# A change to a kernel

A Trainium2 kernel in Tile. Each change is traced through the code before it is run; then its result is given, and at the end why.

## The inputs

From the reference program:

~~~python
D_MODEL = 1024
BATCH = 1
SEQ = 1024
DEPTH = 2
N_MEM = 256
D_MIX = D_MODEL
GROUP_WIDTH = D_MIX // 4
HEAD_DIM = 64
N_HEADS = GROUP_WIDTH // HEAD_DIM
RET_QK_DIM = HEAD_DIM // 2
RET_CHUNK = 128
RW_DECAY_LORA = 64
RW_A_LORA = 64
RW_GATE_LORA = 128
RW_DECAY_SCALE = math.exp(-0.5)
RW_GN_EPS = 64e-5
SSM_STATE = 128
SSM_GROUPS = 2
SSM_CONV = 4
SSM_CHUNK = 128
SSM_XBC = GROUP_WIDTH + 2 * SSM_GROUPS * SSM_STATE
DSA_KV_DIM = HEAD_DIM
IDX_HEADS = 4
IDX_DIM = 32
DSA_TOPK_MAX = 256
DSA_QBLOCK = 128
X_HEADS = 4
X_HEAD_DIM = D_MODEL // X_HEADS
D_FF = 2816
FFN_CONV = 3
ROPE_THETA = 10000.0
NORM_EPS = 1e-6
RET_SPLITS = (N_HEADS * RET_QK_DIM, N_HEADS * RET_QK_DIM, GROUP_WIDTH, GROUP_WIDTH)
RW_SPLITS = (GROUP_WIDTH, GROUP_WIDTH, GROUP_WIDTH, RW_DECAY_LORA, RW_A_LORA, RW_GATE_LORA)
SSM_SPLITS = (GROUP_WIDTH, SSM_XBC, N_HEADS)
DSA_SPLITS = (GROUP_WIDTH, DSA_KV_DIM, DSA_KV_DIM, IDX_HEADS * IDX_DIM, IDX_DIM, IDX_HEADS)
N_IN = sum(GROUP_COLS)
~~~

The reference program's inputs, by name, type and shape:

~~~text
x: float32 [1, 1024, 1024]
mem: float32 [1, 256, 1024]
norm_mix: float32 [2, 1024]
w_in: float32 [2, 1024, 3368]
rwkv_mu: float32 [2, 1024]
rwkv_w0: float32 [2, 256]
rwkv_w2: float32 [2, 64, 256]
rwkv_a0: float32 [2, 256]
rwkv_a2: float32 [2, 64, 256]
rwkv_g2: float32 [2, 128, 256]
rwkv_k_k: float32 [2, 256]
rwkv_k_a: float32 [2, 256]
rwkv_r_k: float32 [2, 4, 64]
rwkv_ln_w: float32 [2, 256]
rwkv_ln_b: float32 [2, 256]
ssm_conv_w: float32 [2, 4, 768]
ssm_conv_b: float32 [2, 768]
ssm_dt_bias: float32 [2, 4]
ssm_a_log: float32 [2, 4]
ssm_d: float32 [2, 4]
ssm_norm: float32 [2, 256]
idx_k_norm: float32 [2, 32]
w_out: float32 [2, 1024, 1024]
norm_cross: float32 [2, 1024]
norm_mem: float32 [2, 1024]
wq_x: float32 [2, 1024, 1024]
wk_x: float32 [2, 1024, 1024]
wv_x: float32 [2, 1024, 1024]
wo_x: float32 [2, 1024, 1024]
norm_ffn: float32 [2, 1024]
w_up: float32 [2, 1024, 5632]
ffn_conv_w: float32 [2, 3, 2816]
ffn_conv_b: float32 [2, 2816]
w_down: float32 [2, 2816, 1024]
norm_final: float32 [1024]
~~~

## The kernel

This version passes the check below. Parts that the changes do not touch are left out, as marked.

~~~python
import math
from contextlib import ExitStack, nullcontext
from itertools import chain, islice
import numpy as np
import concourse.bass as bass
import concourse.tile as tile
from concourse import mybir
F32 = mybir.dt.float32
F32R = mybir.dt.float32r
BF16 = mybir.dt.bfloat16
I32 = mybir.dt.int32
AF = mybir.ActivationFunctionType
OP = mybir.AluOpType
AX = mybir.AxisListType
PSUM = bass.MemoryType.PSUM
DRAM = bass.MemoryType.DRAM
D = 1024
T = 1024
TH = 512
L = 2
NMEM = 256
FF = 2816
KC = D // 128
NF = FF // 128
EPS = 1e-6
RW_C = math.exp(-0.5)
NTOK = 328
TOPK = 256
MP = 8 * 16 * 129
GROUPS = [4, 4, 4, 5, 5]
MO_ORDER = [2, 3, 6, 7, 4, 5, 0, 1]
MO_SPLIT = 5
URGENT = 3000
PRE, AHEAD = 7, 2
RATE = 100, 100
# ... lines 36 to 62 left out
J = {"rw": 0, "ds": 8, "rt": 12, "ss": 16}
VEC = {}
def _vec_layout():
    at = 0
    for name, n in [("nmix", 8), ("ncross", 8), ("nffn", 8), ("nmem", 8), ("mu", 8), ("w0", 2),
                    ("a0", 2), ("kk", 2), ("ka", 2), ("rk", 2), ("lnw", 2), ("lnb", 2), ("cw", 24),
                    ("cb", 6), ("d", 2), ("sn", 2), ("ikg", 1), ("ikgs", 1), ("fcw", 66),
                    ("fcb", 22), ("dtb", 4), ("alog", 4), ("fin", 8)]:
        VEC[name] = at
        at += n
    return at
NV = _vec_layout()
# ... lines 75 to 77 left out
    def angle(half):
        inv = np.float32(10000.0) ** (-np.arange(half, dtype=np.float32) / np.float32(half))
        return (pos[:, None] * inv.astype(np.float32)[None, :]).astype(np.float32).astype(np.float64)
# ... lines 81 to 121 left out
def prep(inp):
# ... lines 123 to 125 left out
    def slabs(w, cols):
        o = np.empty((L, len(cols), 128, KC, len(cols[0])), np.float32)
        for l in range(L):
            for j, cc in enumerate(cols):
                o[l, j] = w[l][:, cc].reshape(KC, 128, len(cc)).transpose(1, 0, 2)
        return o.reshape(L, len(cols), 128, -1)
# ... lines 132 to 151 left out
    def put(name, a, tiles_):
        vec[:, :, VEC[name]:VEC[name] + tiles_] = a.reshape(L, tiles_, 128).transpose(0, 2, 1)
# ... lines 154 to 170 left out
    put("ikg", np.tile(ikg, (1, 4)), 1)
    put("ikgs", np.tile(np.concatenate([ikg[:, 16:], ikg[:, :16]], 1), (1, 4)), 1)
# ... lines 173 to 182 left out
TILES = [(e, c, *(slice(64 * i, 64 * i + 64) for i in (e, c, c ^ e))) for e in range(2) for c in range(2)]
class Slab:
    def __init__(self, hi, lo):
        self.parts = hi, lo
    def __getitem__(self, ix):
        return self.parts[ix[1]][(ix[0],) + tuple(ix[2:])]
class K:
    def __init__(self, ctx, tc, a, out, dbg=None):
        self.tc, self.nc, self.a, self.out, self.dbg = tc, tc.nc, a, out, dbg
        pool = lambda name, bufs, **kw: ctx.enter_context(tc.tile_pool(name=name, bufs=bufs, **kw))
        self.cp = pool("cp", 1)
        self.lp = pool("lp", 1)
        self.hp = pool("hp", 8)
# ... lines 196 to 198 left out
        self.ws = pool("ws", 2)
        self.op = pool("op", 1)
        self.pa = pool("pa", 4, space=PSUM)
        self.pt = self.pa
        self.pr = pool("pr", 2, space=PSUM)
# ... lines 204 to 206 left out
        self.setup()
    def hilo(self, hi, lo, src, lo_eng=None):
        self.nc.scalar.copy(hi, src)
        self.lo(lo, src, hi, lo_eng)
    def lo(self, lo, src, hi, eng=None):
        (eng or self.nc.vector).tensor_tensor(out=lo, in0=src, in1=hi.bitcast(F32), op=OP.subtract)
    def mm(self, out, lhsT, rhs, start=True, stop=True):
        self.nc.tensor.matmul(out, lhsT=lhsT, rhs=rhs, start=start, stop=stop)
    def mm3(self, out, wh, wl, xh, xl, start=True, stop=True):
        self.mm(out, wh, xh, start, False)
        self.mm(out, wh, xl, False, False)
        self.mm(out, wl, xh, False, stop)
    def turn(self, out, x):
        self.nc.tensor.transpose(out, x, self.I)
    def slab(self, src, n=1024):
        with self.urgent():
            raw = self.wr.tile([128, 1024], F32, name="wraw", tag="wraw")
            with self.tc.issue_after(self.first.ins) if 0 < len(self.loads) < 4 else nullcontext():
                self.loads.append(self.nc.sync.dma_start(raw[:, :n], src))
            hi = self.ws.tile([128, 1024], F32R, name="whi", tag="whi")
            lo = self.ws.tile([128, 1024], F32R, name="wlo", tag="wlo")
            self.hilo(hi[:, :n], lo[:, :n], raw[:, :n])
        return Slab(hi, lo)
    def after(self, n):
        return self.tc.issue_after(self.loads[n].ins)
    def dram(self, name, shape, dt=F32):
        return self.dp.tile(list(shape), dt, name=name, tag=name)
    def bc(self, ap, n):
        return ap.to_broadcast([ap.shape[0], n])
    def rsq(self, pool, src, n, scale, eps, name, bufs=None):
        r = pool.tile([128, 16], F32, name=name, tag=name, **({"bufs": bufs} if bufs else {}))
        if isinstance(eps, float):
            self.nc.vector.tensor_scalar(r[:, :n], src, scale, eps, op0=OP.mult, op1=OP.add)
        else:
            self.nc.vector.scalar_tensor_tensor(r[:, :n].rearrange("p (a b) -> p a b", b=eps.shape[-1]),
                                                src.rearrange("p (a b) -> p a b", b=eps.shape[-1]), scale,
                                                eps, op0=OP.mult, op1=OP.add)
        self.nc.gpsimd.tensor_tensor(out=r[:, :n], in0=r[:, :n], in1=self.mhalf[:, :n], op=OP.pow)
        return r
    def setup(self):
        nc, a = self.nc, self.a
        self.vec = self.cp.tile([128, L, NV], F32, name="vec")
        nc.scalar.dma_start(self.vec, a["vec"].rearrange("l p n -> p l n"))
        self.x0 = []
        for k in range(KC):
            t = self.hp.tile([128, TH], F32, name="h", tag="h")
# ... lines 253 to 255 left out
        self.mhalf = self.cp.tile([128, 16], F32, name="mhalf")
        nc.vector.memset(self.mhalf, -0.5)
        early = self.op.tile([128, 16], F32, name="xsm", tag="xsm", bufs=2)
        nc.scalar.activation(early, self.mhalf, AF.Exp)
    def setup2(self):
        nc, a = self.nc, self.a
        self.cm = self.cp.tile([128, 7, 128], F32, name="cm")
        nc.sync.dma_start(self.cm, a["cm"])
        self.I = self.cm[:, 0, :]
# ... lines 265 to 268 left out
        self.Ur = self.cp.tile([128, 128], F32R, name="Ur")
        ur = self.op.tile([128, TH], F32, name="nt", tag="tmp", bufs=6)
        nc.sync.dma_start(ur[:, :128], a["ur"])
        nc.scalar.copy(self.Ur, ur[:, :128])
        hb = self.cp.tile([128, L, 4], F32, name="hb")
# ... lines 274 to 276 left out
        self.hka = self.cp.tile([128, L, 2], F32, name="hka")
        self.hkb = self.cp.tile([128, L, 2], F32, name="hkb")
        nc.vector.tensor_scalar(self.hka, self.V("ka", 2), 0.5, None, op0=OP.mult)
        nc.vector.tensor_scalar(self.hkb, self.V("ka", 2), -0.5, 1.0, op0=OP.mult, op1=OP.add)
        an = self.cp.tile([128, L, 4], F32, name="an")
# ... lines 282 to 284 left out
        self.I2 = self.cp.tile([128, 64], F32, name="I2")
        for o in (0, 64):
            nc.gpsimd.tensor_copy(self.I2[o:o + 64], self.cm[o:o + 64, 0, o:o + 64])
        self.causr = self.cp.tile([128, 128], F32R, name="causr")
        nc.scalar.copy(self.causr, self.causal)
    def V(self, name, n=1, l=None, j=0):
        at = VEC[name] + j
        if l is None:
            return self.vec[:, :, at:at + n]
        return self.vec[:, l, at:at + n]
    def sq_acc(self, acc, x, k, eng=None):
        nc = self.nc
        n = x.shape[-1]
        if k == 0:
            nc.scalar.activation(acc, x, AF.Square)
        else:
            s = self.op.tile([128, TH], F32, name="sq", tag="tmp", bufs=6)
            nc.scalar.activation(s[:, :n], x, AF.Square)
            (eng or (nc.vector if k == KC - 1 else nc.gpsimd)).tensor_tensor(out=acc, in0=acc, in1=s[:, :n], op=OP.add)
    def rstd(self, acc, n, nfeat, side=False):
        nt = n // 128
        ss = (self.px.tile([128, 512], F32, name="ss", tag="px") if side
              else self.pt.tile([128, 512], F32, name="ss", tag="acc"))
        for t in range(nt):
            self.mm(ss[:, t:t + 1], acc[:, t * 128:(t + 1) * 128], self.ones)
        return self.rsq(self.op, ss[:, :nt], nt, 1.0 / nfeat, EPS, "rsn", 3)
    def rstd_bc(self, r, n):
        bcp = self.pt.tile([128, 512], F32, name="rbc", tag="acc")
        for t in range(n // 128):
            self.turn(bcp[:, t * 128:(t + 1) * 128], self.bc(r[:, t:t + 1], 128))
        return bcp
    def gained(self, x, gname, l, k, dst=None):
        hl = dst if dst is not None else self.hn.tile([128, 2, TH], F32R, name="hn", tag="hn")
        g = self.V(gname, 1, l, k)
        self.nc.scalar.mul(hl[:, 0, :], x, g)
        self.nc.vector.scalar_tensor_tensor(hl[:, 1, :], x, g, hl[:, 0, :].bitcast(F32), op0=OP.mult, op1=OP.subtract)
        return hl
    def urgent(self):
        return self.tc.high_priority(offset=URGENT)
    def load_h(self, l, hf, own=None):
        src = self.a["xT"][:, hf * TH:(hf + 1) * TH] if l == 0 else self.spill[hf]
        hs = []
        for k in range(KC):
            t = (own or self.hp).tile([128, TH], F32, name="h", tag="h", bufs=KC)
            with nullcontext() if l or own else self.after(8):
                (self.nc.scalar if l else self.nc.sync).dma_start(t, src[k * 128:(k + 1) * 128, :])
            hs.append(t)
        return hs
    def proj(self, l, hf):
# ... lines 334 to 343 left out
        rb = self.op.tile([128, TH + 2], F32, name="rb", tag="gs", bufs=2)[:, :TH]
        late, behind = [], 1 if l or hf else 2
        def evac(ps, dst):
            e = self.op.tile([128, TH], F32, name="pev", tag="tmp", bufs=6)
            nc.vector.tensor_tensor(out=e, in0=ps, in1=rb, op=OP.mult)
            nc.scalar.dma_start(dst, e)
# ... lines 350 to 357 left out
        for item in order:
# ... lines 359 to 364 left out
            for j in js:
                w = self.slab(self.a["win"][l, J[name] + j])
                ps = self.pa.tile([128, TH], F32, name="pacc", tag="acc")
# ... lines 368 to 390 left out
    def proj_tok(self, l, hn, r, dst):
        pss = [(self.pa if t < 2 else self.pt).tile([128, 512], F32, name="ptok", tag="acc")
# ... lines 393 to 401 left out
        for t in range(4):
            e = self.op.tile([128, TH], F32, name="pev", tag="tmp", bufs=6)
            self.nc.scalar.mul(e[:, :NTOK], pss[t][:, :NTOK], r[:, t:t + 1])
            self.nc.scalar.dma_start(dst[t], e[:, :NTOK])
    def memkv_steps(self, l):
        nc = self.nc
        n = NMEM
        ms = [self.ap_.tile([128, 4, n], F32, name="act", tag="act") for _ in range(2)]
# ... lines 410 to 414 left out
        mn = [self.ap_.tile([128, 2, 2, n], F32R, name="act", tag="act") for _ in range(4)]
# ... lines 416 to 418 left out
        if l == 0:
            acc = self.op.tile([128, TH], F32, name="macc", tag="tmp", bufs=6)[:, :n]
            for k in range(KC):
                self.sq_acc(acc, ms[k], k)
            self.rmem = self.lp.tile([128, 16], F32, name="rmem")
            self.rbm = self.lp.tile([128, n], F32, name="rbm")
# ... lines 425 to 430 left out
        for h in range(4):
            for i in range(2):
                w = self.slab(self.a["wk"][l, 2 * h + i])
                ps = self.pa.tile([128, TH], F32, name="pacc", tag="acc")
# ... lines 435 to 437 left out
                e = self.op.tile([128, TH], F32, name="pev", tag="tmp", bufs=6)
# ... lines 439 to 441 left out
            pss = [self.pt.tile([128, TH], F32, name="pacc", tag="acc") for m in range(2)]
# ... lines 443 to 452 left out
            for m in range(2):
                e = self.op.tile([128, TH], F32, name="pev", tag="tmp", bufs=6)
                nc.scalar.mul(e[:, :256], pss[m][:, :256], self.rmem[:, m:m + 1])
                nc.scalar.dma_start(kv[h, :, 512 + m * 256:512 + (m + 1) * 256], e[:, :256])
            yield 2.6
    def add_h(self, hs, o, ps, acc=None, norm=None, cs=slice(0, TH)):
        h = hs[o][:, cs]
        with self.urgent():
            self.nc.vector.tensor_tensor(out=h, in0=ps, in1=h, op=OP.add)
            if acc is not None:
                if norm:
                    norm[0].append(self.gained(h, norm[1], norm[2], o))
                self.sq_acc(acc[:, cs], h, o)
    def dense(self, l, w, xs, hs, acc, norm):
        for ks in (range(MO_SPLIT), range(MO_SPLIT, KC)):
            for o in range(8):
                s = self.slab(self.a[w][l, o, :, ks[0] * 128:(ks[-1] + 1) * 128], len(ks) * 128)
                ps = self.pa.tile([128, TH], F32, name="pacc", tag="acc")
                for i, k in enumerate(ks):
                    self.mm3(ps, s[:, 0, i * 128:(i + 1) * 128], s[:, 1, i * 128:(i + 1) * 128],
                             xs[k][:, 0, :], xs[k][:, 1, :], i == 0, k == ks[-1])
                self.add_h(hs, o, ps, acc if ks[0] else None, norm)
                yield 0.65 * len(ks)
    def newacc(self, own=None):
        return (own or self.op).tile([128, TH], F32, name="acc", tag="acc", bufs=2 if own else 1)
    def load_mo(self, l, hf, ks, own=None):
        for k in ks:
            i, j = MO_ORDER[k] // 2, MO_ORDER[k] % 2
            ts = []
            for n in (j, j + 2) if i == 3 else (j,):
                t = (own or self.op).tile([128, TH], F32, name="nt", tag="tmp", bufs=4 if own else 6)
                last = self.nc.scalar.dma_start(t, self.MO[l, hf][i][n])
                ts.append(t)
            hl = self.hn.tile([128, 2, TH], F32R, name="hn", tag="hn")
# ... lines 487 to 492 left out
    def outer(self, l, hf, own=None, after=()):
# ... lines 494 to 500 left out
        after = iter(after)
# ... lines 502 to 508 left out
    def cross(self, l, hn, acc, hs, gain):
        nc = self.nc
        rq = self.op.tile([128, 16], F32, name="rq", tag="rq", bufs=1)
        def scales():
            with self.urgent():
                r = self.rstd(acc, TH, D)
                nc.vector.tensor_scalar(rq[:, 0:4], r[:, 0:4], 1.0 / 16, None, op0=OP.mult)
                nc.vector.tensor_scalar(rq[:, 4:8], r[:, 0:4], -1.0 / 16, None, op0=OP.mult)
        def query(h, i):
            s = self.slab(self.a["wq"][l, 2 * h + i])
            ps = self.pa.tile([128, TH], F32, name="pacc", tag="acc")
            for k in range(KC):
                self.mm3(ps, s[:, 0, k * 128:(k + 1) * 128], s[:, 1, k * 128:(k + 1) * 128],
                         hn[k][:, 0, :], hn[k][:, 1, :], k == 0, k == KC - 1)
            q = self.ap_.tile([128, 2, TH], F32R, name="act", tag="act")
            with self.urgent():
                self.hilo(q[:, 0, :], q[:, 1, :], ps)
            return q
        def weights(h, qs):
            kv = self.slab(self.kv[l][h, :, 0:512], 512)
            P = [self.op.tile([128, TH], F32, name="xP", tag="tmp", bufs=6) for _ in range(2)]
            P = [P[t // 2][:, (t % 2) * 256:(t % 2) * 256 + 256] for t in range(4)]
            sm = self.op.tile([128, 16], F32, name="xsm", tag="xsm", bufs=2)
            for tp in range(2):
                lg = self.pt.tile([128, 2, 256], F32, name="lg", tag="acc")
# ... lines 534 to 551 left out
        def turned(h, P):
            PT = []
            for m in range(2):
                ps = self.pt.tile([128, TH], F32, name="ptp", tag="acc")
                for t in range(4):
                    nc.tensor.transpose(ps[:, t * 128:(t + 1) * 128], P[t][:, m * 128:(m + 1) * 128], self.I)
                pt = self.ap_.tile([128, 2, TH], F32R, name="act", tag="act")
                with self.urgent():
                    self.hilo(pt[:, 0, :], pt[:, 1, :], ps)
                PT.append(pt)
            return h, PT
        def attend(h, PT):
            xo = []
            kv = self.slab(self.kv[l][h, :, 512:1024], 512)
            for d in range(2):
                ps = self.pt.tile([128, TH], F32, name="po", tag="acc")
# ... lines 568 to 571 left out
                x = self.ap_.tile([128, 2, TH], F32R, name="act", tag="act")
# ... lines 573 to 576 left out
        def out(hp, xo, os):
            for o in os:
                s = self.slab(self.a["wo2"][l, hp, o])
                for o2 in range(2):
                    ps = self.pa.tile([128, TH], F32, name="pacc", tag="acc")
                    for k in range(4):
                        c = (o2 * 4 + k) * 128
                        self.mm3(ps, s[:, 0, c:c + 128], s[:, 1, c:c + 128], xo[k][:, 0, :], xo[k][:, 1, :],
                                 k == 0, k == 3)
                    self.add_h(hs, 2 * o + o2, ps, acc if hp else None, (hn2, gain, l))
                yield 5.2
# ... lines 588 to 628 left out
    def ffn(self, l, hf, hn, hs, acc, norm):
# ... lines 630 to 636 left out
        def up(f):
            nonlocal rb
            pss = []
            for i in range(2):
                s = self.slab(self.a["wup"][l, 2 * f + i])
                ps = self.pa.tile([128, TH], F32, name="pacc", tag="acc")
# ... lines 643 to 653 left out
            gs = self.op.tile([128, TH + 2], F32, name="gs", tag="gs", bufs=2)
# ... lines 655 to 661 left out
            c = self.op.tile([128, TH], F32, name="cv", tag="tmp", bufs=6)
# ... lines 663 to 668 left out
            th = self.op.tile([128, TH], F32, name="th", tag="tmp", bufs=6)
# ... lines 670 to 672 left out
            u = self.ap_.tile([128, 2, TH], F32R, name="act", tag="act")
# ... lines 674 to 677 left out
        for gi, g in enumerate(groups):
# ... lines 679 to 687 left out
            if last:
                acc = self.op.tile([128, TH + 2], F32, name="acc", tag="gs", bufs=2)[:, :TH]
            parts = [slice(0, TH // 2), slice(TH // 2, TH)] if last and self.own else [slice(0, TH)]
            fin = iter(())
            for cs in parts:
                w = cs.stop - cs.start
                for o in range(0, 8, 2):
                    pair = []
                    for o2 in range(2):
                        s = self.slab(self.a["wdn"][l, o + o2, :, g[0] * 128:(g[0] + n) * 128], n * 128)
                        ps = self.pa.tile([128, TH], F32, name="pacc", tag="acc")[:, :w]
# ... lines 699 to 713 left out
    def finish(self, hf, hs, acc, cs=slice(0, TH)):
        n = cs.stop - cs.start
        r = self.rstd(acc[:, cs], n, D)
        yield 1
        bcp = self.rstd_bc(r, n)[:, :n]
        for k in range(KC):
            t = self.op.tile([128, TH], F32, name="nt", tag="tmp", bufs=6)
            self.nc.vector.scalar_tensor_tensor(t[:, :n], hs[k][:, cs], self.V("fin", 1, 0, k), bcp, op0=OP.mult, op1=OP.mult)
            self.nc.scalar.dma_start(self.out[k * 128:(k + 1) * 128, hf * TH + cs.start:hf * TH + cs.stop], t[:, :n])
        yield 1
    def put_h(self, hf, hs):
        d = self.dram(f"hs{hf}", [D, TH])
        for k in range(KC):
            self.nc.scalar.dma_start(d[k * 128:(k + 1) * 128, :], hs[k])
        self.spill[hf] = d
    def left(self, l, hf):
        yield from self.need(l, hf, "rw0")
        if hf == 0:
            self.layer_consts(l)
            self.S[l] = self.lp.tile([128, 2, 64], F32, name="S", tag="S", bufs=3)
# ... lines 734 to 738 left out
        self.WC = self.lp.tile([128, 2, 8], F32, name="WC", tag="WC", bufs=2)
# ... lines 740 to 763 left out
    def RT(self, name, shape, dt=F32, bufs=None):
        return self.rw.tile([128] + shape, dt, name="r_" + name, tag="r_" + name, bufs=bufs)
    def rw_shift(self, dst, raw, l, hf, c0, tiles):
        nc = self.nc
        for i, j in enumerate(tiles):
            G = self.G[l, hf]["rw"][j]
# ... lines 770 to 782 left out
    def rw_gates(self, l, hf, qr):
        nc, R = self.nc, self.RT
        x2 = R("x2", [2, 256])
        self.rw_shift(x2, R("raw2", [2, 257]), l, hf, qr * 256, (6, 7))
        self.wl = R("wl", [256])
        nc.scalar.activation(self.wl[0:64], x2[0:64, 0, :], AF.Tanh)
        self.al = x2[64:128, 0, :]
        gl = x2[:, 1, :]
        nc.scalar.activation(gl, gl, AF.Tanh, scale=0.5)
        nc.vector.tensor_scalar(gl, gl, 0.5, 0.5, op0=OP.mult, op1=OP.add)
        self.gl = gl
    def rw_pre(self, l, hf, qr, p):
        nc, R = self.nc, self.RT
# ... lines 796 to 798 left out
        ps = lambda nm: self.pr.tile([128, 2, 256], F32, name=nm, tag="pr")
# ... lines 800 to 818 left out
        kk, sq = R("kk", [256]), R("sq", [256])
# ... lines 820 to 852 left out
        am = [self.pr.tile([128, 2, 64], F32, name="pab", tag="pr") for _ in range(2)]
# ... lines 854 to 864 left out
        nc, R, nd = self.nc, self.RT, self.nd
# ... lines 866 to 879 left out
    def mats(self, d, m, n, b):
        return bass.AP(tensor=d.tensor, offset=d.offset + m * MP + b * 64 * 129, ap=[[128, 64], [MP, n], [1, 64]])
    def rw_unit(self, l, u):
        nc, R = self.nc, self.RT
        tt, stt, copy = nc.vector.tensor_tensor, nc.vector.scalar_tensor_tensor, nc.scalar.copy
        ps = lambda nm: [self.pr.tile([128, 8, 64], F32, name=nm, tag="pr") for _ in range(2)]
        I2 = self.I2.rearrange("s (o c) -> s o c", o=1).to_broadcast([128, 2, 64])
        IN = R("IN", [2, 5, 128])
# ... lines 888 to 893 left out
        X = lambda p, e: self.X[:, 4 * p + 2 * (u % 2) + e, :]
        B = R("B", [2, 24, 64])
# ... lines 896 to 906 left out
        KA, KR, BR, AB = (lambda p, e, i=i: B[:, e, 2 * i + p, :] for i in range(4))
# ... lines 908 to 928 left out
        Z = R("Z", [2, 6, 64])
# ... lines 930 to 947 left out
        GG = R("G", [2, 4, 64], bufs=2)
# ... lines 949 to 956 left out
        Q, y = QY[:, 0:2], QY[:, 2:4]
        q = ps("q")
        BF = B.rearrange("s e i t -> s (e i) t")
# ... lines 960 to 980 left out
        S = self.S[l]
        sp, ys = ps("sp")
        for c in range(2):
# ... lines 984 to 990 left out
            S2 = self.lp.tile([128, 2, 64], F32, name="S", tag="S", bufs=3)
            for p in range(2):
                stt(S2[:, p], sp[:, 2 * c + p, :], wc(p, c), Ps[:, c, p], op0=OP.mult, op1=OP.add)
            S = S2
# ... lines 995 to 1000 left out
    def head_bc(self, x, r, n):
        self.nc.vector.tensor_copy(x.rearrange("p (a o) -> p a o", a=n),
                                   r[:, 0:n].rearrange("p (a o) -> p a o", o=1).to_broadcast([128, n, 64]))
        return x
    def rw_out(self, l, hf, qr, p):
        nc, R = self.nc, self.RT
        ts, tt, stt = nc.vector.tensor_scalar, nc.vector.tensor_tensor, nc.vector.scalar_tensor_tensor
        ps = lambda nm: self.pr.tile([128, 512], F32, name=nm, tag="pr")
# ... lines 1009 to 1015 left out
        sq = R("sq", [256])
# ... lines 1017 to 1030 left out
    def ssd(self, l, hf, xp, psum, ptag):
# ... lines 1032 to 1034 left out
        def R(name, shape, dt=F32, bufs=None):
            return xp.tile([128] + shape, dt, name="s_" + name, tag="s_" + name, bufs=bufs)
# ... lines 1037 to 1059 left out
        cdp = psum.tile([128, 512], F32, name="cdp", tag=ptag)
# ... lines 1061 to 1063 left out
        for qr in range(2):
            BC = R("BC", [2, 4, 256], F32R)
# ... lines 1066 to 1103 left out
            ss = psum.tile([128, 512], F32, name="sss", tag=ptag)
            for t in range(2):
                for p in range(2):
                    self.mm(ss[:, t:t + 1], sq[:, p, t * 128:(t + 1) * 128], self.ones, p == 0, p == 1)
            rs = self.rsq(xp, ss[:, 0:2], 2, 1.0 / 256, EPS, "s_rs")
            nb = psum.tile([128, 512], F32, name="snb", tag=ptag)
            for t in range(2):
                self.turn(nb[:, t * 128:(t + 1) * 128], self.bc(rs[:, t:t + 1], 128))
            for p in range(2):
                stt(sq[:, p, :], y[:, p, :], self.V("sn", 1, l, p), nb[:, 0:256], op0=OP.mult, op1=OP.mult)
            nc.sync.dma_start(self.MO[l, hf][2].rearrange("j p t -> p j t")[:, :, c0:c0 + 256], sq)
    def ssd_chunk(self, l, R, BC, xs, y, dt, lhl, cd, c, ci, psum, ptag):
        nc = self.nc
        tt, act = nc.vector.tensor_tensor, nc.scalar.activation
        sl = slice(ci * 128, ci * 128 + 128)
        px = lambda nm: psum.tile([128, 4, 128], F32, name=nm, tag=ptag)
        cau = self.causal
# ... lines 1121 to 1127 left out
        E = R("E", [4, 128])
# ... lines 1129 to 1150 left out
        vv = R("vv", [2, 4, 64], F32R)
        self.hilo(vv[:, 0], vv[:, 1], v)
        vd = R("vd", [2, 4, 64], F32R)
        tt(out=v, in0=v, in1=E[:, :, 127:128].to_broadcast([128, 4, 64]), op=OP.mult)
        self.hilo(vd[:, 0], vd[:, 1], v)
        cb = px("cb")
        for g in range(2):
# ... lines 1158 to 1164 left out
        sh = R("sh", [2, 4, 128], F32R).rearrange("p i (g e) t -> p i g e t", g=2)
        self.hilo(sh[:, 0], sh[:, 1], sc)
        yi = px("yi")
        for g in range(2):
            vs = lambda i: vv[:, i, 2 * g:2 * g + 2, :]
            self.mm3(yi[:, 2 * g:2 * g + 2, :], vs(0), vs(1), sh[:, 0, g], sh[:, 1, g])
        St = self.SS[l]
        if St is not None:
# ... lines 1173 to 1177 left out
        for e in range(2):
            o = slice(64 * e, 64 * e + 64)
            src = yi.rearrange("p (g e) t -> p g e t", g=2)[o, :, e, :]
            if St is not None:
# ... lines 1182 to 1187 left out
        S2 = self.lp.tile([128, 4, 64], F32, name="SSf", tag="SSf", bufs=2)
# ... lines 1189 to 1195 left out
        Sr = self.lp.tile([128, 2, 4, 64], F32R, name="SSr", tag="SSr", bufs=1)
        self.hilo(Sr[:, 0], Sr[:, 1], S2)
        self.SS[l] = (S2, Sr)
    def ret(self, l, hf, xp, quarters, psum, ptag):
# ... lines 1200 to 1203 left out
        def R(name, shape, dt=F32, tag=None):
            tag = tag or name
            return xp.tile([128] + shape, dt, name="e_" + tag, tag="e_" + tag)
        Gr, Gt = self.G[l, hf]["rt"], self.G[l, hf]["tk"]
        for c0 in (w * q for q in quarters):
            cs = slice(c0, c0 + w)
            tcs = slice(hf * TH + c0, hf * TH + c0 + w)
            tb = R("tb", [4, w], tag="sh")
            nc.sync.dma_start(tb, self.a["tab"][0:4].rearrange("j p t -> p j t")[:, :, tcs])
            qk = []
            for i in range(2):
# ... lines 1215 to 1228 left out
            kh = R("kh", [2, w], F32R)
            self.hilo(kh[:, 0], kh[:, 1], qk[1])
            yield 4
            z = []
            for c in range(w // 128):
                yield from self.ret_chunk(l, R, qm, kh, z, Gt[c0 // 128 + c], c, w, psum, ptag)
            z = z[0]
            g, th = R("g", [2, w]), R("th", [2, w])
# ... lines 1237 to 1240 left out
            ss = psum.tile([128, 512], F32, name="ess", tag=ptag)
# ... lines 1242 to 1247 left out
            nb = psum.tile([128, 2, 256], F32, name="enb", tag=ptag)
# ... lines 1249 to 1256 left out
    def ret_chunk(self, l, R, qm, kh, z, gt, ci, w, psum, ptag):
        nc = self.nc
        tt = nc.vector.tensor_tensor
        sl = slice(ci * 128, ci * 128 + 128)
        px = lambda nm: psum.tile([128, 4, 128], F32, name=nm, tag=ptag)
        v = R("v", [256])
        nc.sync.dma_start(v, gt[:, 0:256])
        vv = R("vv", [2, 256], F32R)
        self.hilo(vv[:, 0], vv[:, 1], v)
        sp = px("esc")
        self.mm3(sp, kh[:, 0, sl], kh[:, 1, sl], qm[:, 0, :, sl], qm[:, 1, :, sl])
# ... lines 1268 to 1270 left out
        sh = R("sh", [2, 4, 128], F32R)
        self.hilo(sh[:, 0], sh[:, 1], sc)
        kt = R("kt", [2, 128], F32R)
        ktp = px("ktp")
# ... lines 1275 to 1280 left out
        for p in range(2):
            o, pp = zp[:, 2 * p:2 * p + 2, :], slice(p * 128, p * 128 + 128)
            self.mm3(o, vv[:, 0, pp], vv[:, 1, pp], sh[:, 0, 2 * p:2 * p + 2, :], sh[:, 1, 2 * p:2 * p + 2, :],
                     True, St is None)
# ... lines 1285 to 1289 left out
        for e in range(2):
            o = slice(64 * e, 64 * e + 64)
            nc.scalar.copy(z[0][o, :, sl], zp.rearrange("p (g e) t -> p g e t", g=2)[o, :, e, :])
        yield 4
# ... lines 1294 to 1296 left out
        S2 = self.lp.tile([128, 256], F32, name="RSf", tag="RSf", bufs=2)
# ... lines 1298 to 1302 left out
        Sr = self.lp.tile([128, 2, 256], F32R, name="RSr", tag="RSr", bufs=1)
        self.hilo(Sr[:, 0], Sr[:, 1], S2)
        self.RS[l] = (S2, Sr)
        yield 4
    def dsa_rope(self, x, w, c, s):
        tt = self.nc.vector.tensor_tensor
        tt(out=x, in0=x, in1=c, op=OP.mult)
        tt(out=w, in0=w, in1=s, op=OP.mult)
        tt(out=x, in0=x, in1=w, op=OP.add)
    def dsa(self, l, hf):
# ... lines 1313 to 1315 left out
        def R(name, shape, dt=F32, bufs=None):
            return xp.tile([128] + shape, dt, name="d_" + name, tag="d_" + name, bufs=bufs)
        G, Gt = self.G[l, hf]["ds"], self.G[l, hf]["tk"]
        tcs = slice(hf * TH, hf * TH + TH)
        NS = (hf + 1) * TH
        def tabs(i, j):
            t = R("Q", [2, 4, 128], F32R).rearrange("p a b c -> p a (b c)").bitcast(F32)
            with nullcontext() if l or hf else self.tc.issue_after(self.first.ins):
                nc.sync.dma_start(t[:, 0, :], self.a["tab"][i, :, tcs])
                nc.sync.dma_start(t[:, 1, :], self.a["tab"][j, :, tcs])
            return t[:, 0, :], t[:, 1, :]
        def temps():
            P = R("P", [2, T])
            return P[:, 0, 0:TH], P[:, 0, TH:], P[:, 1, 0:TH], P[:, 1, TH:]
        def rows(j, r0, rep, n):
            return bass.AP(tensor=G.tensor, offset=G.offset + (j * 128 + r0) * TH,
                           ap=[[0, rep], [TH, n], [1, TH]])
        def swap_load(dst, j, r0, half, rep):
            for q in range(rep):
                for i in range(2):
                    at = (2 * q + i) * half
                    nc.sync.dma_start(dst[at:at + half], G[j][r0 + (1 - i) * half:r0 + (2 - i) * half, :])
        def stack(dst, x, mcol):
            hi = R("Q", [2, 4, 128], F32R)[:, 0].rearrange("p a b -> p (a b)")
            nc.scalar.copy(hi, x)
            tt(out=x, in0=x, in1=hi.bitcast(F32), op=OP.subtract)
            ts(x, x, self.cm[:, 6, mcol + 1:mcol + 2], None, op0=OP.mult)
            stt(dst, hi.bitcast(F32), self.cm[:, 6, mcol:mcol + 1], x, op0=OP.mult, op1=OP.add)
        IK = R("IK", [T], F32R)
        x, w, sq, o2 = temps()
        nc.sync.dma_start(x, rows(3, 64, 4, 32))
        nc.sync.dma_start(w, rows(3, 96, 4, 32))
        act(sq, x, AF.Square)
        ss = self.px.tile([128, 512], F32, name="dss", tag="px")
        for t in range(4):
            self.mm(ss[:, t:t + 1], sq[:, t * 128:(t + 1) * 128], self.cm[:, 6, 12:13])
        rs = self.rsq(xp, ss[:, 0:4], 4, 1.0 / 32, EPS, "d_rs")
        nb = self.px.tile([128, 512], F32, name="dnb", tag="px")
        for t in range(4):
            self.turn(nb[:, t * 128:(t + 1) * 128], self.bc(rs[:, t:t + 1], 128))
        c, s = tabs(4, 5)
        stt(x, x, self.V("ikg", 1, l), c, op0=OP.mult, op1=OP.mult)
        stt(w, w, self.V("ikgs", 1, l), s, op0=OP.mult, op1=OP.mult)
        tt(out=x, in0=x, in1=w, op=OP.add)
        tt(out=x, in0=x, in1=nb, op=OP.mult)
        stack(IK[:, tcs], x, 13)
        if hf == 0:
            self.stash = [self.dram(f"{n}{l}", sh) for n, sh in
                          (("sik", [128, TH]), ("sk1", [128, TH]), ("svv", [128, 4, 2, 64]))]
            nc.sync.dma_start(self.stash[0], IK[:, 0:TH].bitcast(F32))
        else:
            nc.sync.dma_start(IK[:, 0:TH].bitcast(F32), self.stash[0])
        x, w, sq, o2 = temps()
        nc.sync.dma_start(x, G[2])
        swap_load(w, 2, 0, 64, 1)
        self.dsa_rope(x, w, *tabs(0, 1))
        qd = self.dram(f"iqd{l}{hf}", [2, 128, TH])
        q2 = R("pt", [2, 2, 256], F32R).rearrange("p a b c -> p a (b c)")
        self.hilo(q2[:, 0], q2[:, 1], x)
        nc.sync.dma_start(qd.rearrange("a p t -> p a t"), q2.bitcast(F32))
        x, w, sq, o2 = temps()
        nc.sync.dma_start(x, G[0])
        nc.sync.dma_start(w, G[1])
        c, s = tabs(6, 7)
        qq = self.dram(f"qqd{l}{hf}", [2, 2, 128, TH])
        for i in range(2):
            q2 = R("pt", [2, 2, 256], F32R).rearrange("p a b c -> p a (b c)")
            o = sq
            a, b = (x, w) if i == 0 else (w, x)
            tt(out=o, in0=a, in1=c, op=OP.mult)
            tt(out=o2, in0=b, in1=s, op=OP.mult)
            tt(out=o, in0=o, in1=o2, op=OP.add if i else OP.subtract)
            self.hilo(q2[:, 0], q2[:, 1], o)
            nc.sync.dma_start(qq[:, i].rearrange("a p t -> p a t"), q2.bitcast(F32))
        yield from self.need(l, hf, "tok")
        iw = R("iw", [4, 4])
        nc.sync.dma_start(iw, Gt.rearrange("t p n -> p t n")[:, :, 320:324])
        ts(iw, iw, float(np.float32(4 ** -0.5 * 32 ** -0.5)), None, op0=OP.mult)
        blocks = [4 * hf + t for t in range(4)]
        SC = {}
        for B in blocks:
            n = (B + 1) * 128
            SC[B] = R(f"SC{B % 4}", [n])
            if B < 2:
                nc.gpsimd.memset(SC[B], 0.0)
                nc.gpsimd.tensor_copy(SC[B][:, n - 128:], self.cm[:, 5, :])
        big = [B for B in blocks if B >= 2]
        rls, ri = R("P", [2, T]).rearrange("p a (b t) -> p (a b) t", b=2), 0
        for B in big:
            n, t0 = (B + 1) * 128, (B % 4) * 128
            IQ = R("Q", [2, 4, 128], F32R)[:, 0]
# ... lines 1407 to 1411 left out
            for s0 in range(0, n, 512):
                m = min(512, n - s0)
                for h in range(4):
                    ps = self.px.tile([128, 512], F32, name="isc", tag="px")
                    self.mm(ps[:, :m], IQ[:, h, :], IK[:, s0:s0 + m])
                    iwh = iw[:, B % 4, h:h + 1]
                    if h == 0:
                        ts(SC[B][:, s0:s0 + m], ps[:, :m], 0.0, iwh, op0=OP.max, op1=OP.mult)
                    else:
                        rl, ri = rls[:, ri, :], (ri + 1) % 4
                        act(rl[:, :m], ps[:, :m], AF.Relu)
                        stt(SC[B][:, s0:s0 + m], rl[:, :m], iwh, SC[B][:, s0:s0 + m], op0=OP.mult, op1=OP.add)
            tt(out=SC[B][:, n - 128:], in0=SC[B][:, n - 128:], in1=self.cm[:, 5, :], op=OP.add)
            yield 20
        yield from self.dsa_select(R, SC, big)
        K1 = R("IK", [T], F32R)
        x, w, sq, o2 = temps()
        nc.sync.dma_start(x, rows(3, 0, 2, 64))
        swap_load(w, 3, 0, 32, 2)
        self.dsa_rope(x, w, *tabs(6, 8))
        stack(K1[:, tcs], x, 15)
        VV = R("VV", [8, 2, 64], F32R)
        v = R("ob", [256]).rearrange("p (a b) -> p a b", a=4)
        nc.sync.dma_start(v, Gt.rearrange("t p n -> p t n")[:, :, 256:320])
        vs = slice(4 * hf, 4 * hf + 4)
        self.hilo(VV[:, vs, 0, :], VV[:, vs, 1, :], v)
        if hf == 0:
            nc.sync.dma_start(self.stash[1], K1[:, 0:TH].bitcast(F32))
            nc.sync.dma_start(self.stash[2], VV[:, 0:4].bitcast(F32))
        else:
            nc.sync.dma_start(K1[:, 0:TH].bitcast(F32), self.stash[1])
            nc.sync.dma_start(VV[:, 0:4].bitcast(F32), self.stash[2])
        for B in blocks:
            self.dsa_attend(l, hf, R, B, SC[B], K1, VV, qq)
            yield 8 + 3 * B
    def dsa_select(self, R, SC, big):
        nc = self.nc
        ts, tt, stt = nc.vector.tensor_scalar, nc.vector.tensor_tensor, nc.vector.scalar_tensor_tensor
        nb = len(big)
        na = nb * 3 // 4
        order = {2: [0, 1], 4: [0, 3, 1, 2]}[nb]
        big = [big[i] for i in order]
        cnt, gt0, thr = R("cnt", [4]), R("gt0", [4]), R("thr", [4])
        sm, smx, pre, cand, add = (R(nm, [4], I32) for nm in ("sm", "smx", "pre", "cand", "add"))
        P = R("P", [2, T])
        junk, junka = P[:, 0, :].bitcast(BF16), P[:, 1, :].bitcast(BF16)
        k = float(TOPK)
        def count(dst, i, c, op):
            n = (big[i] + 1) * 128
            ts(junk[:, :n], SC[big[i]], c, None, op0=op, op1=OP.add, accum_out=dst[:, i:i + 1])
        for i in range(nb):
            count(cnt, i, 0.0, OP.is_ge)
# ... lines 1464 to 1472 left out
        for i in range(nb):
            nc.vector.memset(thr[:, i:i + 1], 511.0 - (big[i] + 1) * 128 if i < na else k)
        nc.vector.memset(pre, 0)
        for b in range(30, -1, -1):
            stt(cand[:, :nb], pre[:, :nb], 1 << b, smx[:, :nb], op0=OP.bitwise_or, op1=OP.bitwise_xor)
            for i in range(nb):
                c = cand[:, i:i + 1].bitcast(F32)
                if i < na:
                    n = (big[i] + 1) * 128
                    nc.scalar.activation(junka[:, :n], SC[big[i]], AF.Sign, bias=c, accum_out=cnt[:, i:i + 1])
                else:
                    count(cnt, i, c, OP.is_ge)
# ... lines 1485 to 1504 left out
        for i in range(nb):
            B = big[i]
            n = (B + 1) * 128
            thr = cand[:, i:i + 1].bitcast(F32)
            e, cu = P[:, 0, :n], P[:, 1, :n]
            ts(e, SC[B], thr, None, op0=OP.is_equal)
            nc.vector.tensor_tensor_scan(cu, e, e, 0.0, op0=OP.add, op1=OP.max)
            stt(cu, cu, cnt[:, i:i + 1], e, op0=OP.is_gt, op1=OP.mult)
            stt(cu, SC[B], thr, cu, op0=OP.is_ge, op1=OP.subtract)
            ts(SC[B], cu, -1.0, 3.0e38, op0=OP.add, op1=OP.mult)
    def dsa_attend(self, l, hf, R, B, bias, K1, VV, qq):
        nc = self.nc
        ts, act = nc.vector.tensor_scalar, nc.scalar.activation
        n, t0 = (B + 1) * 128, (B % 4) * 128
        Q = R("Q", [2, 4, 128], F32R)
        for o in range(2):
            for a in range(2):
                for i in range(2):
                    r = 64 * a + 32 * i
                    nc.sync.dma_start(Q[r:r + 32, o].bitcast(F32), qq[a ^ o, i, :, t0:t0 + 128].rearrange("(h i) t -> i h t", h=4))
        for pairs in ((0, 1),) if 2 * n <= T else ((0,), (1,)):
            PP = R("P", [2, T])
            Ps = {p: PP[:, :, (p - pairs[0]) * TH:] for p in pairs}
            for p in pairs:
                P = Ps[p]
                mx = R("mx", [2, 4], bufs=2)
                for e in range(2):
                    h = 2 * p + e
                    prev = -3.4e38
                    for ci, s0 in enumerate(range(0, n, 512)):
                        m = min(512, n - s0)
                        lg = self.px.tile([128, 512], F32, name="dlg", tag="px")
                        for o in range(2):
                            self.mm(lg[:, :m], Q[:, o, h, :], K1[:, s0:s0 + m], o == 0, o == 1)
                        nc.vector.tensor_tensor_reduce(
                            P[:, e, s0:s0 + m], lg[:, :m], bias[:, s0:s0 + m], 0.125, prev, OP.add, OP.max,
                            mx[:, e, ci:ci + 1])
                        prev = mx[:, e, ci:ci + 1]
                    ts(mx[:, e, 2:3], prev, -1.0, None, op0=OP.mult)
                    act(P[:, e, :n], P[:, e, :n], AF.Exp, bias=mx[:, e, 2:3], accum_out=mx[:, e, 3:4])
                nc.vector.reciprocal(mx[:, :, 3], mx[:, :, 3])
                for e in range(2):
                    ts(P[:, e, :n], P[:, e, :n], mx[:, e, 3:4], None, op0=OP.mult)
            ov = self.px.tile([128, 2, 256], F32, name="dov", tag="px")
            for i, p in enumerate(pairs):
                for s0 in range(0, B + 1, 2):
                    k = min(2, B + 1 - s0)
                    tp = self.px.tile([128, 2, 2, 128], F32, name="dtp", tag="px")
                    for j in range(k):
                        for e in range(2):
                            nc.tensor.transpose(tp[:, j, e, :], Ps[p][:, e, (s0 + j) * 128:(s0 + j + 1) * 128], self.I)
                    pt = R("pt", [2, 2, 256], F32R)
                    self.hilo(pt[:, 0, :k], pt[:, 1, :k], tp[:, :k].rearrange("p j e t -> p j (e t)"))
                    for j in range(k):
                        s = s0 + j
                        v = VV[:, s].rearrange("p i d -> p (i d)")
                        self.mm(ov[:, i, :], v, pt[:, 0, j], s == 0, False)
                        self.mm(ov[:, i, :], v, pt[:, 1, j], False, s == B)
            ob = R("ob", [len(pairs), 256])
            nc.scalar.copy(ob, ov[:, :len(pairs)])
            for i, p in enumerate(pairs):
                for j in range(2):
                    nc.sync.dma_start(self.MO[l, hf][3][2 * j + p].rearrange("(e d) t -> d e t", e=2)[:, :, t0:t0 + 128],
                                      ob[64 * j:64 * j + 64, i].rearrange("d (e t) -> d e t", e=2))
    def layer_consts(self, l):
        nc = self.nc
        self.lo_w = self.lp.tile([128, 512], F32, name="lora", tag="lora", bufs=1)
        with self.after(5):
            nc.sync.dma_start(self.lo_w, self.a["lora"][l])
        self.w2, self.g2 = self.lo_w[:, 0:256], self.lo_w[:, 256:512]
    def right(self, l, hf):
        yield from self.need(l, hf, "ds")
        with self.pool(f"dsa{l}{hf}", 1, "right") as self.xp:
            yield from self.dsa(l, hf)
        if hf == 0:
            yield from self.need(l, hf, "ss", "tok")
            with self.pool(f"ssd{l}{hf}", 1, "right") as xp:
                yield from self.ssd(l, hf, xp, self.px, "px")
            yield from self.need(l, hf, "rt")
            with self.pool(f"reta{l}{hf}", 1, "right") as xp:
                yield from self.ret(l, hf, xp, range(1), self.px, "px")
            self.parts[l, hf].add("ret0")
    def pool(self, name, bufs, side):
        return self.tc.tile_pool(name=name, bufs=bufs, side=side, reuse_waits="tile")
    def run(self):
        self.G, self.kv, self.S = {}, {}, {}
        nc = self.nc
        self.carry = self.lp.tile([128, NF, 2], F32, name="carry")
        self.schedule()
    def need(self, l, hf, *names):
        while not self.parts[l, hf].issuperset(names):
            yield 0
    def step(self, jobs):
        while jobs:
            w = next(jobs[0][1], None)
            if w is not None:
                return w
            jobs.pop(0)
        return 0
    def paced(self, main):
        credit = [0.0, 0.0]
        for w in main:
            for i, jobs in enumerate(self.jobs):
                credit[i] = min(credit[i], 0) + RATE[i] * w
                while credit[i] > 0:
                    w2 = self.step(jobs)
                    if not w2:
                        break
                    credit[i] -= w2
    def drain(self, l, hf):
        for jobs in self.jobs:
            while jobs and jobs[0][0] <= (l, hf):
                self.step(jobs)
    def merged(self, *gens):
        gens = list(gens)
        while gens:
            for g in list(gens):
                w = next(g, None)
                if w is None:
                    gens.remove(g)
                else:
                    yield w
    def clear_xd(self):
        nc = self.nc
        self.xi = 0
        self.xd = [self.dram(f"xd{i}", [16, MP]) for i in range(2)]
        zz = self.op.tile([128, TH], F32, name="nt", tag="tmp", bufs=6)
        nc.gpsimd.memset(zz, 0.0)
        for i in range(2):
            for m in range(0, 16, 8):
                for b in range(2):
                    nc.scalar.dma_start(self.mats(self.xd[i], m, 8, b), zz[0:64].rearrange("p (h t) -> p h t", h=8))
    def schedule(self):
        P, O = self.proj, self.outer
# ... lines 1639 to 1653 left out
def body(tc, a, out):
    with ExitStack() as ctx:
        K(ctx, tc, a, out).run()
def kernel(**inputs):
    import concourse.bacc as _bacc
    from concourse.bass_utils import run_bass_kernel_spmd as _run
    arrays = prep(inputs)
    nc = _bacc.Bacc("TRN2", target_bir_lowering=False, num_devices=1)
    aps = {n: nc.dram_tensor(f"in_{n}_dram", v.shape, F32, kind="ExternalInput").ap() for n, v in arrays.items()}
    out = nc.dram_tensor("out_0_dram", (D, T), F32, kind="ExternalOutput").ap()
    with tile.TileContext(nc, schedule_with_timeline_sim=True) as tc:
        body(tc, aps, out)
    r = _run(nc, [{f"in_{n}_dram": v for n, v in arrays.items()}], core_ids=[0])
    return np.ascontiguousarray(np.asarray(r.results[0]["out_0_dram"]).T)[None]
~~~

## The check

Each version is built for the chip and then run in the instruction-level simulator with its race detector on. The run must end, and the outputs must be finite and agree with the reference within bounds. A version can fail by a data race, a semaphore race, a deadlock, NaN or inf, wrong values, a read of memory that it has not written, or a refusal by the build. The simulator fills memory that was never written with NaN and refuses most reads of bytes that still belong to an earlier tile. Tile gives a tile its slot at its first write; tiles of one tag take their slots in the order in which the code first writes them, while other ready work may be reordered; a deadlock over slots is found when the kernel is built.

## Change 1, to the kernel above

~~~diff
--- before.py
+++ after.py
@@ -1335,8 +1335,7 @@
                 for i in range(2):
                     at = (2 * q + i) * half
                     nc.sync.dma_start(dst[at:at + half], G[j][r0 + (1 - i) * half:r0 + (2 - i) * half, :])
-        def stack(dst, x, mcol):
-            hi = R("Q", [2, 4, 128], F32R)[:, 0].rearrange("p a b -> p (a b)")
+        def stack(dst, x, mcol, hi):
             nc.scalar.copy(hi, x)
             tt(out=x, in0=x, in1=hi.bitcast(F32), op=OP.subtract)
             ts(x, x, self.cm[:, 6, mcol + 1:mcol + 2], None, op0=OP.mult)
@@ -1358,7 +1357,7 @@
         stt(w, w, self.V("ikgs", 1, l), s, op0=OP.mult, op1=OP.mult)
         tt(out=x, in0=x, in1=w, op=OP.add)
         tt(out=x, in0=x, in1=nb, op=OP.mult)
-        stack(IK[:, tcs], x, 13)
+        stack(IK[:, tcs], x, 13, R("pt", [2, 2, 256], F32R)[:, 0].rearrange("p a b -> p (a b)"))
         if hf == 0:
             self.stash = [self.dram(f"{n}{l}", sh) for n, sh in
                           (("sik", [128, TH]), ("sk1", [128, TH]), ("svv", [128, 4, 2, 64]))]
@@ -1387,10 +1386,19 @@
             tt(out=o, in0=o, in1=o2, op=OP.add if i else OP.subtract)
             self.hilo(q2[:, 0], q2[:, 1], o)
             nc.sync.dma_start(qq[:, i].rearrange("a p t -> p a t"), q2.bitcast(F32))
+        kx, kw = (R("pt", [2, 2, 256]).rearrange("p a b c -> p a (b c)")[:, i] for i in range(2))
+        nc.sync.dma_start(kx, rows(3, 0, 2, 64))
+        swap_load(kw, 3, 0, 32, 2)
         yield from self.need(l, hf, "tok")
         iw = R("iw", [4, 4])
         nc.sync.dma_start(iw, Gt.rearrange("t p n -> p t n")[:, :, 320:324])
         ts(iw, iw, float(np.float32(4 ** -0.5 * 32 ** -0.5)), None, op0=OP.mult)
+        VV = R("VV", [8, 2, 64], F32R)
+        v = R("ob", [256]).rearrange("p (a b) -> p a b", a=4)
+        nc.sync.dma_start(v, Gt.rearrange("t p n -> p t n")[:, :, 256:320])
+        vs = slice(4 * hf, 4 * hf + 4)
+        if hf:
+            nc.sync.dma_start(VV[:, 0:4].bitcast(F32), self.stash[2])
         blocks = [4 * hf + t for t in range(4)]
         SC = {}
         for B in blocks:
@@ -1423,24 +1431,16 @@
                         stt(SC[B][:, s0:s0 + m], rl[:, :m], iwh, SC[B][:, s0:s0 + m], op0=OP.mult, op1=OP.add)
             tt(out=SC[B][:, n - 128:], in0=SC[B][:, n - 128:], in1=self.cm[:, 5, :], op=OP.add)
             yield 20
-        yield from self.dsa_select(R, SC, big)
+        self.hilo(VV[:, vs, 0, :], VV[:, vs, 1, :], v)
+        self.dsa_rope(kx, kw, *tabs(6, 8))
         K1 = R("IK", [T], F32R)
-        x, w, sq, o2 = temps()
-        nc.sync.dma_start(x, rows(3, 0, 2, 64))
-        swap_load(w, 3, 0, 32, 2)
-        self.dsa_rope(x, w, *tabs(6, 8))
-        stack(K1[:, tcs], x, 15)
-        VV = R("VV", [8, 2, 64], F32R)
-        v = R("ob", [256]).rearrange("p (a b) -> p a b", a=4)
-        nc.sync.dma_start(v, Gt.rearrange("t p n -> p t n")[:, :, 256:320])
-        vs = slice(4 * hf, 4 * hf + 4)
-        self.hilo(VV[:, vs, 0, :], VV[:, vs, 1, :], v)
+        stack(K1[:, tcs], kx, 15, R("P", [2, T], F32R)[:, 0, 0:TH])
         if hf == 0:
             nc.sync.dma_start(self.stash[1], K1[:, 0:TH].bitcast(F32))
             nc.sync.dma_start(self.stash[2], VV[:, 0:4].bitcast(F32))
         else:
             nc.sync.dma_start(K1[:, 0:TH].bitcast(F32), self.stash[1])
-            nc.sync.dma_start(VV[:, 0:4].bitcast(F32), self.stash[2])
+        yield from self.dsa_select(R, SC, big)
         for B in blocks:
             self.dsa_attend(l, hf, R, B, SC[B], K1, VV, qq)
             yield 8 + 3 * B
~~~

### Trace

1. The hunks, in order.
- Hunk 1: `stack` loses its own `R("Q", ...)` tile and takes `hi` as an argument.
- Hunk 2: the IK call passes `R("pt", [2, 2, 256], F32R)[:, 0]`, tag `d_pt`, as `hi`.
- Hunk 3a: `kx, kw` come from tag `d_pt` in F32, loaded by `rows(3, 0, 2, 64)` and `swap_load`, ahead of `need(l, hf, "tok")`.
- Hunk 3b: `VV` (tag `d_VV`), `v` (tag `d_ob`), the load of `v` and, for hf = 1, the `stash[2]` reload move ahead of the score loop.
- Hunk 4: `hilo` into `VV`, the rope on `kx, kw` with `tabs(6, 8)` (tag `d_Q`) and `stack` into `K1` (tag `d_IK`, `hi` on tag `d_P`) now precede `dsa_select`. The `temps()` call there goes.
No PSUM tile or explicit semaphore is touched.

2. Slots per tag. `right` opens `self.pool(f"dsa{l}{hf}", 1, "right")`, and `R` passes `bufs=None` unless given. So `d_pt`, `d_Q`, `d_P`, `d_IK`, `d_VV` and `d_ob` have one slot each. A tile frees its slot only once all its readers are done.

3. Hunks 1 and 2. The shape of `hi` is `[128, 2, 256]` flattened to `[128, 512]`, equal to `x` (`TH` = 512). The `d_pt` slot stays 2·2·256·4 = 4096 bytes per partition. `nc.scalar.copy(hi, x)` writes all 512 columns before the `tt` and `stt` read them. The tile is freed after the `stt` into `IK[:, tcs]`. The next `d_pt` tile is `q2`, written by `self.hilo(q2[:, 0], q2[:, 1], x)`, which waits on that `stt`. The `stt` needs nothing from `q2`, so the chain is one-way and this hunk is sound.

4. Hunk 3a: one tile or two? The line is `kx, kw = (R("pt", [2, 2, 256]).rearrange("p a b c -> p a (b c)")[:, i] for i in range(2))`. In a generator expression only `range(2)` is evaluated once; the element expression, `R(...)` included, runs on each trip.
- i = 0: `xp.tile(..., tag="d_pt")` makes tile A, and `kx = A[:, 0]`.
- i = 1: a second call makes tile B, and `kw = B[:, 1]`.
Compare `tabs`, which calls `R("Q", ...)` once into `t` and returns `t[:, 0, :], t[:, 1, :]`, and `temps`, which cuts four views from one `P`. The new line gives two tiles of a tag with one slot.

5. The `d_pt` sequence for l = 0, hf = 0, in order of first write: `hi`; `q2` for `qd`; `q2` for i = 0; `q2` for i = 1; A; B; then the `pt` tiles of `dsa_attend`.
- A takes the slot at `nc.sync.dma_start(kx, rows(3, 0, 2, 64))`, after the store `qq[:, 1]` has read the last `q2`.
- B is first written in `swap_load(kw, 3, 0, 32, 2)`: q = 0, i = 0 gives `at` = 0, `dst[0:32]` from `G[3][32:64]`. The others are `dst[32:64]` from rows 0:32, `dst[64:96]` from 32:64 and `dst[96:128]` from 0:32. The first of these needs the slot, which A holds.

6. Can A be freed before B is written? The accessors of A:
- `tt(out=x, in0=x, in1=c, op=OP.mult)` in `dsa_rope`: A and the table.
- `tt(out=x, in0=x, in1=w, op=OP.add)`: reads and writes A, and reads B.
- `stack(K1[:, tcs], kx, 15, ...)`: the copy, `tt`, `ts` and `stt`, all after that add.
The add needs `tt(out=w, in0=w, in1=s, op=OP.mult)`, which needs the four DMAs into B. So B's first DMA waits for A's release, A's release waits for the add, and the add waits for B's DMA. One instruction has both tiles as operands, so no reordering of other ready work breaks the cycle. It does not depend on l or hf, and the first `dsa` call already has it. Is space the issue instead? The tag size is 4096 bytes in F32 as in F32R, and no tag is added, so the pool does not grow; the fault is over slots.

7. Data of hunk 3a, apart from the slot. `kx` and `kw` are `[128, 512]` F32, the shapes that `x, w` had. `rows(3, 0, 2, 64)` gives 2 × 64 rows of 512 and fills every partition. `G[3]` belongs to the part `"ds"`, which `right` awaits with `need(l, hf, "ds")` before `dsa` starts, so the earlier load reads written data.

8. Hunk 3b. `v` reads `Gt`, and the load stands after `yield from self.need(l, hf, "tok")`, like the `iw` load. `v` is `[128, 4, 64]` from columns 256:320. It holds `d_ob` until the `hilo`; the next `ob` tile is in `dsa_attend`, later. For hf = 1, `VV[:, 0:4]` is filled from `stash[2]`, which the hf = 0 call wrote after its `hilo`, and `VV[:, 4:8]` by the `hilo`. For hf = 0 the blocks are 0..3, and `s` reaches 3, inside `vs` = 0:4. Every read row of `VV` has a writer. Lines 1407 to 1411 of `dsa` are left out and are not guessed at.

9. Hunk 4. `tabs(6, 8)` takes `d_Q` after the last `IQ` tile (B = 3 or B = 7), whose readers are the score matmuls; one-way. `K1` takes `d_IK` after the last matmul on `IK[:, s0:s0 + m]`, and for hf = 0 the `stash[0]` store; the printed lines of `dsa_select` do not read `IK`. The new `hi` takes `d_P` after `rls`, whose last reader is the `stt` into `SC[B]`. Its view `[:, 0, 0:512]` is written by the copy before use, and the size 2·1024·4 = 8192 bytes is unchanged. `P` in `dsa_select` follows once the `stt` into `K1` ends. The ScalarE copy and the VectorE operations have SBUF operands starting at partition 0, which is legal. The removed `temps()` tile carried only the wait for `dsa_select` to free `d_P`, which these loads no longer need.

10. Weighing. Steps 3, 7, 8 and 9 close on printed lines. Steps 4 to 6 give a fault that holds on every schedule: `kx` and `kw` are separate tiles of the single-slot tag `d_pt`, and the add in `dsa_rope` needs both alive. A deadlock over slots is found when the kernel is built, ahead of any simulated read or value. The forecast is a deadlock reported at build, in the first `dsa` call.

Verdict before the run: it deadlocks (chance of passing: 3 in 100).

### Result

The version deadlocked.

~~~text
DeadlockException: Deadlock detected!
Tile lora_14047 (needed by I-14048, InstDMACopy from kernel.py::1573) is waiting for a slot of tag 'lora' (without tag= or offset=, a tile's tag is its name) of pool 'lp' (bufs=1); all of that tag's slots are held by lora_664.
Tile d_pt_439 (needed by I-441, InstDMACopy from kernel.py::1337) is waiting for a slot of tag 'd_pt' (without tag= or offset=, a tile's tag is its name) of pool 'dsa00' (bufs=1); all of that tag's slots are held by d_pt_438.
Tile d_Q_1188 (needed by I-1189, InstDMACopy from kernel.py::1524) is waiting for a slot of tag 'd_Q' (without tag= or offset=, a tile's tag is its name) of pool 'dsa00' (bufs=1); all of that tag's slots are held by d_Q_971.
Tile h_17375 (needed by I-17376, InstDMACopy from kernel.py::330) is waiting for a slot of tag 'h' (without tag= or offset=, a tile's tag is its name) of pool 'hp' (bufs=8); all of that tag's slots are held by h_9642, h_9644, h_9646, h_9648, h_9650, h_9652, h_9654, h_9656.
Tile esc_4090 (needed by I-4091, InstMatmult from kernel.py::214) is waiting for a slot of tag 'pr' of pool 'pr' (bufs=2); all of that tag's slots are held by edp_4075, ezp_4059.
Tile e_vv_4087 (needed by I-4088, InstTensorCopy from kernel.py::209) is waiting for a slot of tag 'e_vv' (without tag= or offset=, a tile's tag is its name) of pool 'ret00' (bufs=1); all of that tag's slots are held by e_vv_4042.
Tile gs_11239 (needed by I-11240, InstMemset from kernel.py::656) is waiting for a slot of tag 'gs' (without tag= or offset=, a tile's tag is its name) of pool 'op' (bufs=2); all of that tag's slots are held by gs_11083, gs_11161.
Tile whi_9722 (needed by I-9724, InstTensorCopy from kernel.py::209) is waiting for a slot of tag 'whi' (without tag= or offset=, a tile's tag is its name) of pool 'ws' (bufs=2); all of that tag's slots are held by whi_9676, whi_9699.
[cut]
~~~

## Trying a fix

Steps 4 to 6 found it: `d_pt_439`, needed by the `swap_load` DMA at line 1337, is `kw`'s tile, and `d_pt_438` is `kx`'s, in `bufs=1`. A repair can cut both views from one tile, keeping the early loads; no other printed line repeats the slip.

~~~diff
--- before.py
+++ after.py
@@ -1387,5 +1387,6 @@
             self.hilo(q2[:, 0], q2[:, 1], o)
             nc.sync.dma_start(qq[:, i].rearrange("a p t -> p a t"), q2.bitcast(F32))
-        kx, kw = (R("pt", [2, 2, 256]).rearrange("p a b c -> p a (b c)")[:, i] for i in range(2))
+        kxw = R("pt", [2, 2, 256]).rearrange("p a b c -> p a (b c)")
+        kx, kw = kxw[:, 0], kxw[:, 1]
         nc.sync.dma_start(kx, rows(3, 0, 2, 64))
         swap_load(kw, 3, 0, 32, 2)
~~~

One `d_pt` tile now serves both loads, so for its slot `swap_load` waits only for the last `q2` reader. The tag stays at 4096 bytes. The tile lives until `stack` into `K1` ends, before `dsa_attend` needs `d_pt`. The longer lives of `VV`, `v` and `K1` are one-way on the printed lines. The risk is a second fault hidden by the first, through a left-out line of `dsa_select` or `dsa` that takes `d_pt`, `d_ob` or `d_IK`; it looks small. Chance of passing: 90 in 100.

The patched version passed the check.

The run confirms that the build no longer deadlocks and that the simulated outputs pass; the patched version was not run on a chip. The patch cures the fault for the check, adds no order and gives up no part of the change. No run tested a moved hunk alone, so none is proven singly. The forecast's risk over left-out lines of `dsa` and `dsa_select` was a guess, and no fault from them showed.

## Why change 1 failed

The rule that decides the case comes from the check's description and the message: a tile takes its slot at its first write and waits while all slots of its tag are held. Two tiles of a one-slot tag therefore cannot both be operands of one instruction.

Before the change, `x` and `w` were views of one tile from `temps()`, so both loads filled a single slot.

On a chip. The build stops while the instructions are being ordered, so no program exists and nothing reaches a chip.

The trace in hindsight. Step 4 decided it by counting two `R` calls in the generator, and step 6 closed the cycle through the add in `dsa_rope`. Steps 4 to 6 hold.

Steps 7 and 8 rested on left-out lines for what the parts "ds" and "tok" cover. Step 9 rested on left-out lines for the readers of `IQ` and for parts of `dsa_select`. Step 10 therefore said too much with "close on printed lines". The patched version keeps the other hunks unchanged, so its passing run agrees with steps 3, 7, 8 and 9 without testing any of them alone.

To carry over. When a change unpacks several views from a generator or comprehension, count how many times the tile-making call runs. If the tiles share a tag and must be live together, because one instruction needs them both or because a later use of one depends on the other, compare that count with the tag's `bufs`.
